# A change to a kernel

A Trainium2 kernel in Tile. Each change is traced through the code before it is run; then its result is given, and at the end why.

## The inputs

From the reference program:

~~~python
D_MODEL = 2048
BATCH = 1
SEQ = 512
DEPTH = 1
D_MIX = D_MODEL
NSA_HEADS = 16
NSA_KV_GROUPS = 4
NSA_REP = NSA_HEADS // NSA_KV_GROUPS
HEAD_DIM = 64
NSA_WIDTH = NSA_HEADS * HEAD_DIM
GMLP_WIDTH = D_MIX - NSA_WIDTH
GMLP_GROUPS = 8
GMLP_GROUP_DIM = GMLP_WIDTH // GMLP_GROUPS
GMLP_CHUNK = 128
CMP_BLOCK = 32
CMP_STRIDE = 16
CMP_HIDDEN = 256
SEL_BLOCK = 64
SEL_TOPK = 16
WINDOW = 512
Q_BLOCK = 128
N_BRANCH = 3
Q_COLS = NSA_WIDTH
KV_COLS = NSA_KV_GROUPS * HEAD_DIM
GATE_COLS = NSA_HEADS * N_BRANCH
IN_COLS = Q_COLS + 6 * KV_COLS + GATE_COLS + 2 * GMLP_WIDTH
D_FF = 5632
CONV_WIDTH = 3
NORM_EPS = 1e-6
LN_EPS = 1e-5
NEG_BIG = -1e30
SEL_BIG = 1e9
kernel_name = "hybrid_nsa_gmlp_convffn"
_drawn_inputs = setup_inputs
def setup_inputs(seed: int = 0) -> dict:
    key = jax.random.key(seed)
    ks = jax.random.split(key, 18)
    f32 = jnp.float32
    nrm = lambda k, shape, s: jax.random.normal(k, shape, f32) * s
    return {
        "x": nrm(ks[0], (BATCH, SEQ, D_MODEL), 1.0),
        "attn_norm_w": 1.0 + nrm(ks[1], (D_MODEL,), 0.02),
        "w_in": nrm(ks[2], (D_MODEL, IN_COLS), D_MODEL ** -0.5),
        "q_norm_w": 1.0 + nrm(ks[3], (HEAD_DIM,), 0.02),
        "k_norm_w": 1.0 + nrm(ks[4], (N_BRANCH, HEAD_DIM), 0.02),
        "cmp_pos": nrm(ks[5], (2, CMP_BLOCK, HEAD_DIM), 0.1),
        "cmp_w1": nrm(ks[6], (2, CMP_BLOCK * HEAD_DIM, CMP_HIDDEN), (CMP_BLOCK * HEAD_DIM) ** -0.5),
        "cmp_w2": nrm(ks[7], (2, CMP_HIDDEN, HEAD_DIM), CMP_HIDDEN ** -0.5),
        "gmlp_ln_w": 1.0 + nrm(ks[8], (GMLP_WIDTH,), 0.02),
        "gmlp_ln_b": nrm(ks[9], (GMLP_WIDTH,), 0.02),
        "spatial_w": nrm(ks[10], (GMLP_GROUPS, GMLP_CHUNK, GMLP_CHUNK), 0.5 * GMLP_CHUNK ** -0.5),
        "spatial_b": 1.0 + nrm(ks[11], (GMLP_GROUPS, GMLP_CHUNK), 0.1),
        "w_out": nrm(ks[12], (D_MIX, D_MODEL), D_MIX ** -0.5),
        "ffn_norm_w": 1.0 + nrm(ks[13], (D_MODEL,), 0.02),
        "w_up": nrm(ks[14], (D_MODEL, 2 * D_FF), D_MODEL ** -0.5),
        "conv_w": nrm(ks[15], (CONV_WIDTH, 2 * D_FF), CONV_WIDTH ** -0.5),
        "conv_b": nrm(ks[16], (2 * D_FF,), 0.02),
        "w_down": nrm(ks[17], (D_FF, D_MODEL), D_FF ** -0.5),
    }
def setup_inputs(seed=0):
    import zlib
    import numpy as np
    out = dict(_drawn_inputs(seed))
    spreads = {}
    factors = {'attn_norm_w': 4.316,
     'q_norm_w': 8.0,
     'k_norm_w': 8.0,
     'gmlp_ln_w': 8.0,
     'gmlp_ln_b': 8.0,
     'ffn_norm_w': 4.065,
     'conv_b': 4.262}
    for name, (base, spread) in spreads.items():
        noise = np.random.default_rng([zlib.crc32(name.encode()), seed]).standard_normal(out[name].shape)
        drawn = base * np.exp(spread * noise) if base else spread * noise
        out[name] = jnp.asarray(drawn.astype(out[name].dtype))
    for name, factor in factors.items():
        out[name] = (out[name] * factor).astype(out[name].dtype)
    return out
~~~

## The kernel

This version passes the check below. Parts that the changes do not touch are left out, as marked.

~~~python
from contextlib import ExitStack
import numpy as np
import concourse.bass as bass
import concourse.tile as tile
from concourse import mybir
from concourse.masks import make_identity
from concourse._compat import with_exitstack
F32 = mybir.dt.float32
F32R = mybir.dt.float32r
I32 = mybir.dt.int32
AF = mybir.ActivationFunctionType
ALU = mybir.AluOpType
PSUM = bass.MemoryType.PSUM
DRAM = bass.MemoryType.DRAM
P = 128
T = 512
D = 2048
KT = D // P
NH, NG, R, DH = 16, 4, 4, 64
NCMP, CS, CB = 31, 16, 32
FF = 5632
FT = FF // P
NEG = -1e34
FLOOR = -1e31
SLOPES = np.power(2.0, -8.0 * np.arange(1, NH + 1) / NH).astype(np.float32)
S1, S2, S3 = 368, 320, 384
FILL = (1, 4, 2, 1)
CHUNKS = (12, 12, 10, 10)
@with_exitstack
def layer(ctx: ExitStack, tc: tile.TileContext, xT, xtok, anw, fnw, w_kc, w_zv, w_zu, w_s1, w_s2, w_s3,
          w_q, cw1, cw2, cpos, qnw, knw, lnw, lnb, spw, spb, woa, wob, wu, wd, cv, dtab, ctab, out):
    nc = tc.nc
    V, A, G, TE = nc.vector, nc.scalar, nc.gpsimd, nc.tensor
    def pool(name, bufs=1, side=None, **kw):
        return tc.tile_pool(name=name, bufs=bufs, side=side, reuse_waits="tile", **kw)
    const = ctx.enter_context(pool("const"))
    ctx_b = ExitStack()
    ctx_g = ExitStack()
    acst = ctx_b.enter_context(pool("acst", side="right"))
    ident = const.tile([P, P], F32, name="ident")
    make_identity(nc, ident)
    ones = const.tile([P, 1], F32, name="ones")
    V.memset(ones, 1.0)
    anw_s = acst.tile([P, KT], F32, name="anw_s")
    nc.sync.dma_start(anw_s, anw)
    warm = const.tile([P, 1], F32, name="warm")
    A.activation(warm, ones, AF.Gelu_apprx_tanh)
    fnw_s = const.tile([P, KT], F32, name="fnw_s")
    G.dma_start(fnw_s, fnw)
    cv_s = const.tile([P, 2 * FT, 4], F32, name="cv_s")
    G.dma_start(cv_s, cv)
    qnw_s = acst.tile([P, NH, DH], F32, name="qnw_s")
# ... lines 53 to 55 left out
    dist = acst.tile([P, T], F32, name="dist")
    G.dma_start(dist, dtab)
    cdist = acst.tile([P, 4, 32], F32, name="cdist")
    G.dma_start(cdist, ctab)
    knw_s = acst.tile([P, 3, DH], F32, name="knw_s")
    for i in range(3):
        G.dma_start(knw_s[:, i], knw[i:i + 1].to_broadcast([P, DH]))
    cpos_s = acst.tile([P, 2, 16], F32, name="cpos_s")
    G.dma_start(cpos_s, cpos)
    gates = acst.tile([P, 4, 48], F32, name="gates")
    rstd = const.tile([P, 4], F32, name="rstd")
    rrow = const.tile([P, T], F32, name="rrow")
    small = ctx.enter_context(pool("small", 2))
    def rsqrt(dst, x):
        n = x.free_size() if hasattr(x, "free_size") else x.shape[-1]
        t = small.tile([P, 32], F32, tag="nt", name="nt")[:, :n]
        ti = small.tile([P, 32], I32, tag="nti", name="nti")[:, :n]
        y = small.tile([P, 32], F32, tag="ny", name="ny")[:, :n]
        V.tensor_scalar(ti, x.bitcast(I32), 1, None, op0=ALU.logical_shift_right)
        V.tensor_scalar(y.bitcast(I32), ti, -1.0, float(0x5F3759DF), op0=ALU.mult, op1=ALU.add)
        for i in range(3):
            V.tensor_tensor(t, x, y, op=ALU.mult)
            V.tensor_tensor(t, t, y, op=ALU.mult)
            V.tensor_scalar(t, t, -0.5, 1.5, op0=ALU.mult, op1=ALU.add)
            V.tensor_tensor(y if i < 2 else dst, y, t, op=ALU.mult)
    def mean_rsqrt(dst, ss, n, eps):
        m = small.tile([P, 32], F32, tag="nm", name="nm")[:, :ss.shape[-1]]
        V.tensor_scalar(m, ss, 1.0 / n, eps, op0=ALU.mult, op1=ALU.add)
        rsqrt(dst, m)
    wraw = ctx.enter_context(pool("wraw", 3))
    wsp = ctx.enter_context(pool("wsp", 3))
    chunks = []
    for j in range(8):
# ... lines 89 to 121 left out
    def load_next(parts=1):
        if len(raws) < len(chunks):
            ap, n = chunks[len(raws)]
            t = wraw.tile([P, 1024], F32, tag="wraw", name="wraw")[:, :n]
            for i in range(parts):
                s = slice(n * i // parts, n * (i + 1) // parts)
                nc.sync.dma_start(t[:, s], ap[:, s])
            raws.append((t, n))
    def split_part(t, n, hi, lo, j, parts, eng):
        s = slice(n * j // parts, n * (j + 1) // parts)
        A.copy(hi[:, s], t[:, s])
        eng.tensor_tensor(lo[:, s], t[:, s], hi[:, s].bitcast(F32), op=ALU.subtract)
    def split_next(parts=0):
        i = len(splits)
        if i < len(chunks):
# ... lines 137 to 139 left out
            hi = wsp.tile([P, 1024], F32R, tag="whi", name="whi")[:, :n]
            lo = wsp.tile([P, 1024], F32R, tag="wlo", name="wlo")[:, :n]
            if not parts:
                parts = 2 if i == 0 else 1
                for j in range(parts):
                    split_part(t, n, hi, lo, j, parts, V)
            splits.append((hi, lo))
            return t, n, hi, lo
    def next_w():
        i = st["i"]
        st["i"] += 1
        while len(splits) < min(i + 2, len(chunks)):
            split_next()
        return splits[i]
    pend = []
    def later(n, fn, *a):
        pend.append([n, fn, a])
    def tick():
        for e in list(pend):
            e[0] -= 1
            if e[0] <= 0:
                pend.remove(e)
                e[1](*e[2])
    def mm3(o, ah, al, bh, bl, start, stop):
        TE.matmul(o, ah, bh, start=start, stop=False)
        TE.matmul(o, ah, bl, start=False, stop=False)
        TE.matmul(o, al, bh, start=False, stop=stop)
    def panel_fm(banks, hs, nk, hook=None):
        for j in range(nk // 2):
            hi, lo = next_w()
            for c in range(4):
                for k in range(2):
                    kt = 2 * j + k
                    w = slice(k * 512 + c * 128, k * 512 + c * 128 + 128)
                    mm3(banks[c], hi[:, w], lo[:, w], hs[kt][0], hs[kt][1], kt == 0, kt == nk - 1)
            if hook:
                hook(j)
            tick()
    def panel_tm(banks, hs, n, hook=None):
        for j in range(8):
            hi, lo = next_w()
            for t in range(4):
                s = slice(t * 128, t * 128 + 128)
                for k in range(2):
                    kt = 2 * j + k
                    w = slice(k * n, k * n + n)
                    o = banks[t][:, :n]
                    TE.matmul(o, hs[kt][0][:, s], hi[:, w], start=kt == 0, stop=False)
                    TE.matmul(o, hs[kt][0][:, s], lo[:, w], start=False, stop=False)
                    TE.matmul(o, hs[kt][1][:, s], hi[:, w], start=False, stop=kt == 15)
            if hook:
                hook(j)
            tick()
    def split(dh, dl, x, eng=None):
        A.copy(dh, x)
        (eng or V).tensor_tensor(dl, x, dh.bitcast(F32), op=ALU.subtract)
    KC = [acst.tile([P, P], F32R, name=f"kc{i}") for i in range(2)]
    VC = acst.tile([32, NG, P], F32R, name="vc")
    dram = ctx.enter_context(pool("dram", space=DRAM))
    QD = [dram.tile([P, R * T], F32R, name=f"qd{g}") for g in range(NG)]
    KD = [dram.tile([P, NG, 4, 2, P], F32R, name=f"kd{i}") for i in range(2)]
    VD = [dram.tile([P, 1024], F32R, name=f"vd{g}") for g in range(NG)]
    AD = [dram.tile([P, 4, 4, P], F32R, name=f"ad{g}") for g in range(NG)]
    with pool("h") as hp, \
            pool("pan", space=PSUM) as pan, \
            pool("mis", 4, space=PSUM) as mis:
        def newpanel():
            return [pan.tile([P, T], F32, tag=f"pb{i}", name=f"pb{i}") for i in range(4)]
        def row_bcast():
            b = pan.tile([P, T], F32, tag="pb0", name="rowb")
            for t in range(4):
                TE.transpose(b[:, t * 128:(t + 1) * 128], rstd[:, t:t + 1].to_broadcast([P, P]), ident)
            A.copy(rrow, b)
        H = []
        for k in range(KT):
            H.append((hp.tile([P, T], F32R, name=f"hh{k}"), hp.tile([P, T], F32R, name=f"hl{k}")))
        gm = ExitStack()
        gm1 = gm.enter_context(pool("gm1"))
        v_s = gm1.tile([P, 4, 1024], F32, name="v_s")
        vsum = gm1.tile([P, 2, 4], F32, name="vsum")
        with pool("cmp") as cp, pool("xin", 3) as xin:
            banks = [mis.tile([P, T], F32, tag="misc", name=f"kv{i}") for i in range(4)]
            ssq = cp.tile([P, 4, 2], F32, name="ssq")
            def load_x(j):
                x2 = xin.tile([P, 2, T], F32, tag="x2", name="x2")
                for k in range(2):
                    nc.sync.dma_start(x2[:, k], xT[j, :, k * T:(k + 1) * T])
                    if j == 0 and k == 0:
                        load_next(2)
                if j == 0:
                    load_next()
                for k in range(2):
                    kt = 2 * j + k
                    A.activation(H[kt][0], x2[:, k], AF.Copy, scale=anw_s[:, kt:kt + 1])
                    V.scalar_tensor_tensor(H[kt][1], x2[:, k], anw_s[:, kt:kt + 1], H[kt][0].bitcast(F32),
                                           op0=ALU.mult, op1=ALU.subtract)
            def sumsq(i):
                t, hf = divmod(i, 2)
                xt = xin.tile([P, 1024], F32, tag="x2", name="xt")
                G.dma_start(xt, xtok[t * 128:(t + 1) * 128, hf * 1024:(hf + 1) * 1024])
                A.activation(xt, xt, AF.Square, accum_out=ssq[:, t, hf:hf + 1])
            load_x(0)
            load_x(1)
            def hook(j):
                if j + 2 < 8:
                    load_x(j + 2)
                if j == 0:
                    sumsq(7)
                if j < 7:
                    sumsq(j)
                if j == 7:
                    s4 = small.tile([P, 4], F32, name="s4")
                    V.tensor_tensor(s4, ssq[:, :, 0], ssq[:, :, 1], op=ALU.add)
                    mean_rsqrt(rstd, s4, D, 1e-6)
                    later(1, row_bcast)
            panel_fm(banks, H, KT, hook)
            BLK = [None, None]
            z = cp.tile([P, 16 * NG], F32, name="z")
            V.memset(z, 0.0)
            def blocks(v, banks):
                bh = cp.tile([P, 16, NG, 32], F32R, tag="bh", name="bh", bufs=2)
                bl = cp.tile([P, 16, NG, 32], F32R, tag="bl", name="bl", bufs=2)
                for b in (bh, bl):
                    V.tensor_copy(b[:, :, :, 31], z.rearrange("p (a b) -> p a b", a=16))
                for f in range(2):
                    raw = cp.tile([P, T], F32, tag="raw", name="raw", bufs=2)
                    V.tensor_tensor(raw, banks[2 * v + f], rrow, op=ALU.mult)
                    for gp in range(2):
                        g = 2 * f + gp
                        rg = cp.tile([P, T], F32, tag="rg", name="rg", bufs=2)
# ... lines 270 to 273 left out
                        bt = cp.tile([P, 2, 8, 31], F32, tag="bt", name="bt")
                        for i in range(2):
                            V.tensor_tensor(bt[:, i], rv[:, :, i:i + NCMP, 0],
                                            cpos_s[:, v, 8 * i:8 * i + 8].rearrange("p (l o) -> p l o", o=1)
                                            .to_broadcast([P, 8, NCMP]), op=ALU.add)
                        bt = bt.rearrange("p i l n -> p (i l) n")
                        A.copy(bh[:, :, g, :31], bt)
                        V.tensor_tensor(bl[:, :, g, :31], bt, bh[:, :, g, :31].bitcast(F32), op=ALU.subtract)
                BLK[v] = bh, bl
            for v in range(2):
                later(1 + v, blocks, v, banks)
            def compress(v):
                bh, bl = BLK[v]
                o = mis.tile([P, T], F32, tag="misc", name="co")[:, :256]
                for j in range(4):
                    hi, lo = next_w()
                    for k in range(4):
                        l2 = 4 * j + k
                        w = slice(k * 256, k * 256 + 256)
                        ah = bh[:, l2].rearrange("p g n -> p (g n)")
                        al = bl[:, l2].rearrange("p g n -> p (g n)")
                        TE.matmul(o, ah, hi[:, w], start=l2 == 0, stop=False)
                        TE.matmul(o, ah, lo[:, w], start=False, stop=False)
                        TE.matmul(o, al, hi[:, w], start=False, stop=l2 == 15)
                ge = cp.tile([P, 256], F32, tag="ge", name="ge", bufs=2)
                A.activation(ge, o, AF.Gelu_apprx_tanh)
                w2 = cp.tile([P, 2, DH], F32, tag="w2", name="w2")
                G.dma_start(w2, cw2[v].rearrange("p (k d) -> p k d", k=2))
                w2h = cp.tile([P, 2, DH], F32R, tag="w2h", name="w2h", bufs=2)
                w2l = cp.tile([P, 2, DH], F32R, tag="w2l", name="w2l", bufs=2)
                split(w2h, w2l, w2)
                later(1, compress2, v, ge, w2h, w2l)
            def compress2(v, ge, w2h, w2l):
                tb = mis.tile([P, T], F32, tag="misc", name="ct")
                for k in range(2):
                    TE.transpose(tb[:, k * 128:(k + 1) * 128], ge[:, k * 128:(k + 1) * 128], ident)
                gh = cp.tile([P, 256], F32R, tag="gh", name="gh")
                gl = cp.tile([P, 256], F32R, tag="gl", name="gl")
                split(gh, gl, tb[:, :256])
                later(1, compress3, v, gh, gl, w2h, w2l)
            def compress3(v, gh, gl, w2h, w2l):
                o2 = mis.tile([P, T], F32, tag="misc", name="co2")[:, :DH]
                for k in range(2):
                    s = slice(k * 128, k * 128 + 128)
                    TE.matmul(o2, gh[:, s], w2h[:, k], start=k == 0, stop=False)
                    TE.matmul(o2, gh[:, s], w2l[:, k], start=False, stop=False)
                    TE.matmul(o2, gl[:, s], w2h[:, k], start=False, stop=k == 1)
                if v == 0:
                    cs = small.tile([P, 1], F32, name="cs")
                    sq = cp.tile([P, DH], F32, tag="sq", name="sq")
                    A.activation(sq, o2, AF.Square, accum_out=cs)
                    cr = small.tile([P, 1], F32, name="cr")
                    mean_rsqrt(cr, cs, DH, 1e-6)
                    kd = cp.tile([P, 2, DH], F32, tag="kd", name="kd")
                    for i in range(2):
                        V.scalar_tensor_tensor(kd[:, i], o2, cr, knw_s[:, 0], op0=ALU.mult, op1=ALU.mult)
                    later(1, compress4, kd)
                else:
                    vt = cp.tile([P, P], F32R, tag="vt", name="vt")
                    split(vt[:, :DH], vt[:, DH:], o2)
                    for g in range(NG):
                        A.copy(VC[:, g], vt[g * 32:(g + 1) * 32].bitcast(F32))
            def compress4(kd):
                tk = mis.tile([P, T], F32, tag="misc", name="ctk")[:, :P]
                TE.transpose(tk, kd.rearrange("p a d -> p (a d)"), ident)
                split(KC[0], KC[1], tk)
            for p in range(2):
                banks = newpanel()
                panel_tm(banks, H, 512, lambda j: compress(p) if j == (5, 1)[p] else None)
                for t in range(4):
                    A.activation(v_s[:, t, p * 512:(p + 1) * 512], banks[t], AF.Gelu_apprx_tanh,
                                 scale=rstd[:, t:t + 1], accum_out=vsum[:, p, t:t + 1])
        bp = ctx_g.enter_context(pool("b", side="right"))
        BB = [[bp.tile([P, T], F32R, name=f"bb{f}_{i}") for i in range(2)] for f in range(8)]
        with pool("ln") as gp:
            lnw_s = gp.tile([P, 1024], F32, name="lnw_s")
            G.dma_start(lnw_s, lnw.to_broadcast([P, 1024]))
            lnb_s = gp.tile([P, 1024], F32, name="lnb_s")
            G.dma_start(lnb_s, lnb.to_broadcast([P, 1024]))
            mu = gp.tile([P, 4], F32, name="mu")
            nmu = gp.tile([P, 4], F32, name="nmu")
            vss = gp.tile([P, 4], F32, name="vss")
            vr = gp.tile([P, 4], F32, name="vr")
            V.tensor_tensor(mu, vsum[:, 0], vsum[:, 1], op=ALU.add)
            V.tensor_scalar(nmu, mu, -1.0 / 1024, None, op0=ALU.mult)
            V.tensor_scalar(mu, mu, 1.0 / 1024, None, op0=ALU.mult)
            for t in range(4):
                jk = gp.tile([P, 1024], F32, tag="jk", name="jk")
                A.activation(jk, v_s[:, t], AF.Square, bias=nmu[:, t:t + 1], accum_out=vss[:, t:t + 1])
            mean_rsqrt(vr, vss, 1024, 1e-5)
            for t in range(4):
                V.tensor_scalar(v_s[:, t], v_s[:, t], mu[:, t:t + 1], vr[:, t:t + 1], op0=ALU.subtract,
                                op1=ALU.mult)
                V.tensor_tensor(v_s[:, t], v_s[:, t], lnw_s, op=ALU.mult)
                V.tensor_tensor(v_s[:, t], v_s[:, t], lnb_s, op=ALU.add)
        with pool("gm2") as gp:
            spb_s = gp.tile([P, 8, P], F32, name="spb_s")
            G.dma_start(spb_s.rearrange("p g t -> p (g t)"), spb.to_broadcast([P, 1024]))
            wth = gp.tile([P, 8, P], F32R, name="wth")
            wtl = gp.tile([P, 8, P], F32R, name="wtl")
            for i in range(2):
                gs = slice(4 * i, 4 * i + 4)
                wt = gp.tile([P, 4, P], F32, tag="wt", name="wt")
# ... lines 377 to 380 left out
            vmix = gp.tile([P, 8, T], F32, name="vmix")
            def mix(g):
                vh = gp.tile([P, 4, P], F32R, tag="vh", name="vh", bufs=2)
                vl = gp.tile([P, 4, P], F32R, tag="vl", name="vl", bufs=2)
                split(vh, vl, v_s[:, :, g * 128:(g + 1) * 128])
                o = mis.tile([P, T], F32, tag="misc", name="mo")
                for n in range(4):
                    mm3(o[:, n * 128:(n + 1) * 128], vh[:, n], vl[:, n], wth[:, g], wtl[:, g], True, True)
                V.tensor_tensor(vmix[:, g].rearrange("p (n t) -> p n t", n=4), o.rearrange("p (n t) -> p n t", n=4),
                                spb_s[:, g:g + 1].to_broadcast([P, 4, P]), op=ALU.add)
            for p in range(2):
                banks = newpanel()
                def hook(j):
                    if p == 0 and j >= 4:
                        mix(2 * (j - 4))
                        mix(2 * (j - 4) + 1)
                panel_fm(banks, H, KT, hook)
                for c in range(4):
                    f = 4 * p + c
                    u = gp.tile([P, T], F32, tag="u", name="u", bufs=2)
# ... lines 401 to 405 left out
        def heads_norm(y, n, w):
            x, sq = y[:, :, 1], y[:, :, 0]
            ss = small.tile([P, 32], F32, tag="hss", name="hss")[:, :n]
            V.tensor_tensor(sq, x, x, op=ALU.mult)
            V.tensor_reduce(ss, sq, axis=mybir.AxisListType.X, op=ALU.add)
            r = small.tile([P, 32], F32, tag="hr", name="hr")[:, :n]
            mean_rsqrt(r, ss, DH, 1e-6)
            V.tensor_tensor(x, x, r.rearrange("p (n o) -> p n o", o=1).to_broadcast([P, n, DH]), op=ALU.mult)
            V.tensor_tensor(x, x, w, op=ALU.mult)
        def evac(tk, banks, n):
            ys = []
            for t in range(4):
                y = tk.tile([P, n, 2, DH], F32, tag="y", name="y", bufs=4)
                A.activation(y[:, :, 1], banks[t][:, :n * DH].rearrange("p (h d) -> p h d", d=DH), AF.Copy,
                             scale=rstd[:, t:t + 1])
                ys.append(y)
            return ys
        with pool("tokq") as tk:
            QT = [tk.tile([P, 4, T], F32R, name=f"qt{g}") for g in range(NG)]
            def queries(q, t, p):
                heads_norm(q, 8, qnw_s[:, p * 8:p * 8 + 8])
                A.copy(q[:, :, 0].bitcast(F32R), q[:, :, 1])
                V.tensor_tensor(q[:, :, 1], q[:, :, 1], q[:, :, 0], op=ALU.subtract)
            def queries_t(q, t, p):
                for gl in range(2):
                    o = mis.tile([P, T], F32, tag="misc", name="qo")
                    for r in range(R):
                        TE.transpose(o[:, r * 128:(r + 1) * 128], q[:, gl * 4 + r].rearrange("p a d -> p (a d)"),
                                     ident)
                    dst = QT[2 * p + gl][:, :, t * 128:(t + 1) * 128]
                    ov = o.rearrange("p (r c) -> p r c", r=R)
                    if gl:
                        A.copy(dst, ov)
                    else:
                        V.tensor_copy(dst, ov)
            def qsave(g):
                nc.sync.dma_start(QD[g].bitcast(F32), QT[g].rearrange("p r t -> p (r t)").bitcast(F32))
            for p in range(2):
                banks = newpanel()
                panel_tm(banks, H, 512)
                for t, y in enumerate(evac(tk, banks, 8)):
                    later(t + 1, queries, y, t, p)
                    later(t + 3, queries_t, y, t, p)
                for i in range(2):
                    later(7 + i, qsave, 2 * p + i)
            banks = newpanel()
            panel_tm(banks, H, S1)
        grp0 = ctx_g.enter_context(pool("grp0", side="right"))
        def group_tiles(pl):
            return (pl.tile([P, R, T], F32R, tag="qt", name="qt"),
                    [pl.tile([P, 4, 2, P], F32R, tag=f"k{i}", name=f"k{i}") for i in range(2)],
                    pl.tile([P, 4, 2, P], F32R, tag="vt", name="vt"))
        def load_q(g, t):
            G.dma_start(t[0].rearrange("p r t -> p (r t)"), QD[g])
        def load_k(g, t):
            for i in range(2):
                G.dma_start(t[1][i], KD[i][:, g])
        def load_v(g, t):
            G.dma_start(t[2].rearrange("p k b c -> p (k b c)"), VD[g])
        first = group_tiles(grp0)
        with pool("tok") as tk:
            VT = tk.tile([P, NG, 4, 2, P], F32R, name="vt")
            def vsplit(t, src, g0, n, br):
                dst = VT[:, g0:g0 + n, t, br]
                s = src.rearrange("p (g d) -> p g d", d=DH)
                A.activation(dst[:, :, :DH], s, AF.Copy, scale=rstd[:, t:t + 1])
                V.scalar_tensor_tensor(dst[:, :, DH:], s, rstd[:, t:t + 1], dst[:, :, :DH].bitcast(F32),
                                       op0=ALU.mult, op1=ALU.subtract)
            def keys(kd, t, br):
                heads_norm(kd, NG, knw_s[:, 1 + br:2 + br].to_broadcast([P, NG, DH]))
                A.copy(kd[:, :, 0], kd[:, :, 1])
            def keys_t(kd, t, br):
                o = mis.tile([P, T], F32, tag="misc", name="ko")
                for g in range(NG):
                    TE.transpose(o[:, g * 128:(g + 1) * 128], kd[:, g].rearrange("p a d -> p (a d)"), ident)
                kh, kl = [tk.tile([P, NG, P], F32R, tag=f"ks{i}", name=f"ks{i}", bufs=2) for i in range(2)]
                split(kh, kl, o.rearrange("p (g c) -> p g c", g=NG))
                G.dma_start(KD[0][:, :, t, br], kh)
                G.dma_start(KD[1][:, :, t, br], kl)
            for t, y in enumerate(evac(tk, banks, NG)):
                later(t + 1, keys, y, t, 0)
                later(t + 3, keys_t, y, t, 0)
            for t in range(4):
                A.activation(gates[:, t], banks[t][:, 256:304], AF.Copy, scale=rstd[:, t:t + 1])
                vsplit(t, banks[t][:, 304:368], 0, 1, 0)
            A.activation(gates, gates, AF.Tanh, scale=0.5)
            V.tensor_scalar(gates, gates, 0.5, 0.5, op0=ALU.mult, op1=ALU.add)
            banks = newpanel()
            panel_tm(banks, H, S2)
            for t, y in enumerate(evac(tk, banks, NG)):
                later(t + 1, keys, y, t, 1)
                later(t + 3, keys_t, y, t, 1)
            later(7, load_q, 0, first)
            later(7, load_k, 0, first)
            for t in range(4):
                vsplit(t, banks[t][:, 256:320], 1, 1, 0)
            banks = newpanel()
            panel_tm(banks, H, S3)
            for t in range(4):
                vsplit(t, banks[t][:, 0:128], 2, 2, 0)
                vsplit(t, banks[t][:, 128:384], 0, 4, 1)
            for g in range(NG):
                G.dma_start(VD[g], VT[:, g].rearrange("p k b c -> p (k b c)"))
                if g == 0:
                    load_v(0, first)
    res_p = ctx.enter_context(pool("res"))
    X1 = [res_p.tile([P, T], F32, name=f"x1_{f}") for f in range(KT)]
    with pool("att") as ap, pool("ps_s", 3, space=PSUM) as pss, pool("ps_t", 3, space=PSUM) as pst, \
            pool("ps_o", 1, space=PSUM) as pso, pool("ps_f", 1, space=PSUM) as psf:
        def load_group(g):
            t = group_tiles(ap if g % 2 else grp0)
            load_q(g, t)
            load_k(g, t)
            load_v(g, t)
            return t
        class Unit:
            def __init__(self, g, qb, grp):
                self.g, self.qb, self.grp = g, qb, grp
                self.nk = (qb + 1) * 128
                self.qs = slice(qb * 128, qb * 128 + 128)
            def start(self):
                qt = self.grp[0]
                self.mx = ap.tile([P, R, 4], F32, tag="mx", name="mx", bufs=2)
                self.sm = ap.tile([P, 3, R], F32, tag="sm", name="sm", bufs=2)
                self.mc = ap.tile([P, R], F32, tag="mc", name="mc", bufs=2)
                self.ps = ps = pss.tile([P, T], F32, tag="s", name="pc")[:, :128]
                for r in range(R):
                    for i in range(2):
                        TE.matmul(ps[:, r * 32:(r + 1) * 32], qt[:, r, self.qs], KC[i][:, g * 32:(g + 1) * 32],
                                  start=i == 0, stop=i == 1)
            def soft_c(self):
                g, qb, ps = self.g, self.qb, self.ps
                self.pc = pc = ap.tile([P, R, 32], F32, tag="pcs", name="pcs", bufs=2)
                for r in range(R):
                    V.tensor_tensor_reduce(out=pc[:, r], in0=ps[:, r * 32:(r + 1) * 32], in1=cdist[:, qb],
                                           scale=-float(SLOPES[g * 4 + r]), scalar=-FLOOR, op0=ALU.add, op1=ALU.min,
                                           accum_out=self.mc[:, r:r + 1])
                V.tensor_tensor(pc, self.mc.rearrange("p (r o) -> p r o", o=1).to_broadcast([P, R, 32]), pc,
                                op=ALU.subtract)
                A.activation(pc, pc, AF.Exp)
                V.tensor_reduce(self.sm[:, 0], pc, axis=mybir.AxisListType.X, op=ALU.add)
                self.pb = [ap.tile([P, R, T], F32, tag="pb", name="pb", bufs=4)[:, :, :self.nk] for _ in range(2)]
            def scores(self, r):
                qt, kt, vt = self.grp
                qb = self.qb
                self.s = []
                for b in range((qb + 2) // 2):
                    k0, k1 = 2 * b, min(2 * b + 2, qb + 1)
                    n = k1 - k0
                    s = pss.tile([P, T], F32, tag="s", name="s")[:, :n * 256]
                    for i in range(2):
                        TE.matmul(s, qt[:, r, self.qs], kt[i][:, k0:k1].rearrange("p k b c -> p (k b c)"),
                                  start=i == 0, stop=i == 1)
                    self.s.append(s.rearrange("p (k r c) -> p k r c", r=2, c=128))
            def soft(self, r):
                qb, pb = self.qb, self.pb
                nb = len(self.s)
                mx = self.mx[:, r]
                for b, sv in enumerate(self.s):
                    k0, k1 = 2 * b, min(2 * b + 2, qb + 1)
                    n = k1 - k0
                    c0 = T - self.nk + k0 * 128
                    for br in range(2):
                        V.tensor_tensor_reduce(
                            out=pb[br][:, r, k0 * 128:k1 * 128].rearrange("p (k c) -> p k c", c=128),
                            in0=sv[:, :, br], in1=dist[:, c0:c0 + n * 128].rearrange("p (k c) -> p k c", c=128),
                            scale=-float(SLOPES[self.g * 4 + r]), scalar=mx[:, 2 + br:3 + br] if b else 3e38,
                            op0=ALU.add, op1=ALU.min,
                            accum_out=mx[:, br:br + 1] if b == nb - 1 else mx[:, 2 + br:3 + br])
            def exp(self, r):
                pb, mx = self.pb, self.mx[:, r]
                for br in range(2):
                    A.activation(pb[br][:, r], pb[br][:, r], AF.Exp, bias=mx[:, br:br + 1], scale=-1.0,
                                 accum_out=self.sm[:, 1 + br, r:r + 1])
            def norm(self):
                g, qb, sm, pc = self.g, self.qb, self.sm, self.pc
# ... lines 582 to 587 left out
                for k in range(qb + 1):
                    for br in range(2):
                        t = self.pb[br][:, :, k * 128:(k + 1) * 128]
                        G.tensor_tensor(t, t, sm[:, 1 + br].rearrange("p (r o) -> p r o", o=1).to_broadcast([P, R, P]),
                                        op=ALU.mult)
                self.todo = [(32, [pc[:, r] for r in range(R)], VC[:, g])]
                for k in range(qb + 1):
                    for br in range(2):
                        self.todo.append((P, [self.pb[br][:, r, k * 128:(k + 1) * 128] for r in range(R)],
                                          self.grp[2][:, k, br]))
            def part(self, i):
                c = {3: (0, 1, 2, 3, 3), 5: (0, 1, 3, 4, 5), 7: (0, 1, 3, 5, 7), 9: (0, 1, 4, 7, 9)}[len(self.todo)]
                return range(c[i], c[i + 1])
            def flip(self, i):
                rows, srcs, vw = self.todo[i]
                pt = pst.tile([P, T], F32, tag="pt", name="pt")
                for r in range(R):
                    TE.transpose(pt[:rows, r * 128:(r + 1) * 128], srcs[r], ident)
                ph = ap.tile([P, T], F32R, tag="ph", name="ph", bufs=3)
                pl = ap.tile([P, T], F32R, tag="pl", name="pl", bufs=3)
                split(ph[:rows], pl[:rows], pt[:rows])
                self.todo[i] = rows, ph, pl, vw
            def values(self, i):
                rows, ph, pl, vw = self.todo[i]
                if i == 0:
                    self.o = pso.tile([P, T], F32, tag="o", name="o")
                TE.matmul(self.o, vw, ph[:rows], start=i == 0, stop=False)
                TE.matmul(self.o, vw, pl[:rows], start=False, stop=i == len(self.todo) - 1)
            def fold1(self):
                self.fo = ap.tile([P, T], F32, tag="fo", name="fo")
                A.copy(self.fo[64:128], self.o[64:128])
            def fold2(self):
                self.af = af = ap.tile([P, 2, P], F32, tag="af", name="af")
                ov = self.o.rearrange("p (f r c) -> p f r c", f=2, r=2)
                fv = self.fo.rearrange("p (f r c) -> p f r c", f=2, r=2)
                for r in range(2):
                    V.tensor_tensor(af[r * 64:(r + 1) * 64], ov[0:64, :, r], fv[64:128, :, r], op=ALU.add)
            def fold3(self):
                at = ap.tile([P, 4, P], F32R, tag="at", name="at", bufs=1)
                split(at[:, 0:2], at[:, 2:4], self.af)
                nc.sync.dma_start(AD[self.g][:, :, self.qb].bitcast(F32), at.bitcast(F32))
        def filler():
            for f in range(KT):
                nc.sync.dma_start(X1[f], xT[f // 2, :, (f % 2) * T:(f % 2 + 1) * T])
                bank = psf.tile([P, T], F32, tag="f", name="f")
                hi, lo = splits[st["i"]]
                st["i"] += 1
                nxt = split_next(2)
                for k in range(8):
                    if k in (1, 4):
                        split_part(*nxt, k // 4, 2, V if f == KT - 1 else G)
                    w = slice(k * 128, k * 128 + 128)
                    mm3(bank, hi[:, w], lo[:, w], BB[k][0], BB[k][1], k == 0, k == 7)
                    yield (X1[f], bank) if k == 7 else None
        fill = filler()
        def add(x):
            if x:
                V.tensor_tensor(x[0], x[1], x[0], op=ALU.add)
        def slot(u, r, n):
            cur = unit(u)
            old, part = (unit(u - 2), 3) if r == 0 else (unit(u - 1), r - 1)
            items = list(old.part(part)) if old else []
            for i in items[:2] if r != 1 else ():
                old.flip(i)
            done = unit(u - 2)
            if r == 1 and done:
                done.fold1()
            if cur:
                if r == 0:
                    cur.start()
                cur.scores(r)
            last = (cur, r - 1) if r else (unit(u - 1), 3)
            if last[0]:
                last[0].exp(last[1])
            x = None
            for _ in range(n):
                add(x)
                x = next(fill, None)
            if cur:
                if r == 0:
                    cur.soft_c()
                cur.soft(r)
            add(x)
            if r == 0 and unit(u - 1):
                unit(u - 1).norm()
# ... lines 673 to 676 left out
            if r == 1 and old:
                old.flip(0)
                return
            for i in items[2:]:
                old.flip(i)
# ... lines 682 to 685 left out
        def unit(u):
            return U[u] if 0 <= u < len(U) else None
        units = [(g, qb) for g in range(NG) for qb in range(4)]
        grps = [first] + [None] * 3
        U = []
        while len(splits) < st["i"] + 1:
            split_next()
        with tc.manual_schedule(engines={mybir.EngineType.SP, mybir.EngineType.PE, mybir.EngineType.DVE, mybir.EngineType.Activation}):
            for _ in range(8):
                add(next(fill))
            for u in range(len(units) + 2):
                if u < len(units):
                    g, qb = units[u]
                    U.append(Unit(g, qb, grps[g]))
                for r in range(R if u <= len(units) else 3):
                    slot(u, r, FILL[r] if u < 12 else FILL[r] // 2 + (r == 0))
                    if u < len(units) and qb == 1 and r == 2 and g + 1 < NG:
                        grps[g + 1] = load_group(g + 1)
            for x in fill:
                add(x)
    ctx_g.close()
    sacc = ctx.enter_context(pool("sacc")).tile([P, T], F32, name="sacc")
    with pool("ps1", 2, space=PSUM) as pan:
        def newpanel():
            return [pan.tile([P, T], F32, tag=f"pb{i}", name=f"pb{i}") for i in range(4)]
        xw = ctx.enter_context(pool("xw"))
        XW = [[xw.tile([P, T], F32R, name=f"x{i}{k}") for i in "hl"] for k in range(KT)]
        def ffn_in(k):
            xh, xl = XW[k]
            A.activation(xh, X1[k], AF.Copy, scale=fnw_s[:, k:k + 1])
            V.scalar_tensor_tensor(xl, X1[k], fnw_s[:, k:k + 1], xh.bitcast(F32), op0=ALU.mult, op1=ALU.subtract)
        with ctx_b, pool("a", side="right") as apool, pool("sq", 2) as sp:
            CAT = []
            for g in range(NG):
                t = apool.tile([P, 4, T], F32R, name=f"a{g}")
# ... lines 721 to 723 left out
            for p in range(4):
                banks = newpanel()
                panel_fm(banks, CAT, 8)
                for c in range(4):
# ... lines 728 to 731 left out
                    else:
                        sq = sp.tile([P, T], F32, tag="sq", name="sq")
# ... lines 734 to 736 left out
        with pool("g", 12) as gpool, pool("cv") as cvp:
            def rstd2(j):
                if j == 4:
                    b = pan.tile([P, T], F32, tag="pb0", name="sb")
                    for t in range(4):
                        TE.matmul(b[:, t:t + 1], sacc[:, t * 128:(t + 1) * 128], ones, start=True, stop=True)
                    mean_rsqrt(rstd, b[:, :4], D, 1e-6)
                if j == 6:
                    b = pan.tile([P, T], F32, tag="pb0", name="sb2")
                    for t in range(4):
                        TE.transpose(b[:, t * 128:(t + 1) * 128], rstd[:, t:t + 1].to_broadcast([P, P]), ident)
                    A.copy(rrow, b)
            HN = [cvp.tile([P, 2 + T], F32, name=f"hn{i}") for i in range(4)]
# ... lines 750 to 752 left out
            for ci, c in enumerate(CHUNKS):
                GT = []
                for p in range(f0 // 2, (f0 + c) // 2):
                    banks = newpanel()
                    panel_fm(banks, XW, KT, rstd2 if p == 0 else None)
                    for i in range(2):
                        f = 2 * p + i
                        y = []
                        for half in range(2):
# ... lines 762 to 764 left out
                            a = cvp.tile([P, T], F32, tag="ya", name="ya", bufs=3)
# ... lines 766 to 771 left out
                        gh = gpool.tile([P, T], F32R, tag="gh", name="gh")
                        gl = gpool.tile([P, T], F32R, tag="gl", name="gl")
# ... lines 774 to 784 left out
def _distance_tables():
    d = np.arange(128)[:, None] + 384 - np.arange(T)[None, :]
    t = np.arange(T).reshape(4, 128, 1).transpose(1, 0, 2)
    n = np.arange(32)
    c = t - (n * CS + 15.5)
    ok = (n * CS + CB - 1 <= t) & (n < NCMP)
    return np.where(d >= 0, -d, NEG).astype(np.float32), np.where(ok, -c, NEG).astype(np.float32)
def _layout(i):
    def panels(w, n):
        k, m = w.shape
        return w.reshape(k // 256, 2, P, m // n, n).transpose(3, 0, 2, 1, 4).reshape(m // n, k // 256, P, 2 * n)
# ... lines 796 to 828 left out
_INS = ["xT", "xtok", "anw", "fnw", "w_kc", "w_zv", "w_zu", "w_s1", "w_s2", "w_s3", "w_q", "cw1", "cw2", "cpos",
        "qnw", "knw", "lnw", "lnb", "spw", "spb", "woa", "wob", "wu", "wd", "cv", "dtab", "ctab"]
def build(nc, shapes):
    args = [nc.dram_tensor(f"in_{n}_dram", shapes[n], F32, kind="ExternalInput").ap() for n in _INS]
    args.append(nc.dram_tensor("out_0_dram", (KT, P, T), F32, kind="ExternalOutput").ap())
    with tile.TileContext(nc) as tc:
        layer(tc, *args)
def kernel(**inputs):
    import concourse.bacc as _bacc
    from concourse.bass_utils import run_bass_kernel_spmd as _run
    nc = _bacc.Bacc("TRN2", target_bir_lowering=False, num_devices=1)
    z = {k: np.ascontiguousarray(v) for k, v in _layout(inputs).items()}
    build(nc, {k: v.shape for k, v in z.items()})
    r = _run(nc, [{f"in_{n}_dram": z[n] for n in _INS}], core_ids=[0])
    o = r.results[0]["out_0_dram"]
    return np.ascontiguousarray(o.reshape(D, T).T).reshape(1, T, D)
~~~

## The check

Each version is built for the chip and then run in the instruction-level simulator with its race detector on. The run must end, and the outputs must be finite and agree with the reference within bounds. A version can fail by a data race, a semaphore race, a deadlock, NaN or inf, wrong values, a read of memory that it has not written, or a refusal by the build. The simulator fills memory that was never written with NaN and refuses most reads of bytes that still belong to an earlier tile. Tile gives a tile its slot at its first write; tiles of one tag take their slots in the order in which the code first writes them, while other ready work may be reordered; a deadlock over slots is found when the kernel is built. The race detector takes semaphore waits and drains, with what follows from them, as order. Queue order serves between TensorE's matmuls and transposes, except in the row-tile case below; on another engine it does not order a compute instruction's write after an earlier compute instruction's read, whatever the distance. It also counts as data races, when nothing orders them, two engines on one PSUM bank and 32-partition quadrant, reads included; two matmuls from different row tiles of one tiling mode into one bank and quadrant; and two Pool instructions in which different Q7 cores both read or both write the same 16 partitions, the cores being counted from each operand's start partition. A wait on an engine's compute instruction covers its earlier compute instructions. Most reads of SBUF or PSUM bytes last written under another tensor's name are refused, padding included.

## Change 1, to the kernel above

~~~diff
--- before.py
+++ after.py
@@ -42,7 +42,7 @@
     ones = const.tile([P, 1], F32, name="ones")
     V.memset(ones, 1.0)
     anw_s = acst.tile([P, KT], F32, name="anw_s")
-    nc.sync.dma_start(anw_s, anw)
+    G.dma_start(anw_s, anw)
     warm = const.tile([P, 1], F32, name="warm")
     A.activation(warm, ones, AF.Gelu_apprx_tanh)
     fnw_s = const.tile([P, KT], F32, name="fnw_s")
@@ -196,7 +196,7 @@
     KC = [acst.tile([P, P], F32R, name=f"kc{i}") for i in range(2)]
     VC = acst.tile([32, NG, P], F32R, name="vc")
     dram = ctx.enter_context(pool("dram", space=DRAM))
-    QD = [dram.tile([P, R * T], F32R, name=f"qd{g}") for g in range(NG)]
+    QD = [dram.tile([P, R, T], F32R, name=f"qd{g}") for g in range(NG)]
     KD = [dram.tile([P, NG, 4, 2, P], F32R, name=f"kd{i}") for i in range(2)]
     VD = [dram.tile([P, 1024], F32R, name=f"vd{g}") for g in range(NG)]
     AD = [dram.tile([P, 4, 4, P], F32R, name=f"ad{g}") for g in range(NG)]
@@ -206,7 +206,7 @@
         def newpanel():
             return [pan.tile([P, T], F32, tag=f"pb{i}", name=f"pb{i}") for i in range(4)]
         def row_bcast():
-            b = pan.tile([P, T], F32, tag="pb0", name="rowb")
+            b = pan.tile([P, T], F32, tag="pb3", name="rowb")
             for t in range(4):
                 TE.transpose(b[:, t * 128:(t + 1) * 128], rstd[:, t:t + 1].to_broadcast([P, P]), ident)
             A.copy(rrow, b)
@@ -235,7 +235,7 @@
                                            op0=ALU.mult, op1=ALU.subtract)
             def sumsq(i):
                 t, hf = divmod(i, 2)
-                xt = xin.tile([P, 1024], F32, tag="x2", name="xt")
+                xt = xin.tile([P, 1024], F32, tag="xt", name="xt", bufs=2)
                 G.dma_start(xt, xtok[t * 128:(t + 1) * 128, hf * 1024:(hf + 1) * 1024])
                 A.activation(xt, xt, AF.Square, accum_out=ssq[:, t, hf:hf + 1])
             load_x(0)
@@ -243,15 +243,7 @@
             def hook(j):
                 if j + 2 < 8:
                     load_x(j + 2)
-                if j == 0:
-                    sumsq(7)
-                if j < 7:
-                    sumsq(j)
-                if j == 7:
-                    s4 = small.tile([P, 4], F32, name="s4")
-                    V.tensor_tensor(s4, ssq[:, :, 0], ssq[:, :, 1], op=ALU.add)
-                    mean_rsqrt(rstd, s4, D, 1e-6)
-                    later(1, row_bcast)
+                sumsq(j)
             panel_fm(banks, H, KT, hook)
             BLK = [None, None]
             z = cp.tile([P, 16 * NG], F32, name="z")
@@ -280,6 +272,12 @@
                         A.copy(bh[:, :, g, :31], bt)
                         V.tensor_tensor(bl[:, :, g, :31], bt, bh[:, :, g, :31].bitcast(F32), op=ALU.subtract)
                 BLK[v] = bh, bl
+            def stat():
+                s4 = small.tile([P, 4], F32, name="s4")
+                V.tensor_tensor(s4, ssq[:, :, 0], ssq[:, :, 1], op=ALU.add)
+                mean_rsqrt(rstd, s4, D, 1e-6)
+            stat()
+            row_bcast()
             for v in range(2):
                 later(1 + v, blocks, v, banks)
             def compress(v):
@@ -420,8 +418,20 @@
                              scale=rstd[:, t:t + 1])
                 ys.append(y)
             return ys
+        grp0 = ctx_g.enter_context(pool("grp0", side="right"))
+        def group_tiles(pl):
+            return (pl.tile([P, R, T], F32R, tag="qt", name="qt"),
+                    [pl.tile([P, 4, 2, P], F32R, tag=f"k{i}", name=f"k{i}") for i in range(2)],
+                    pl.tile([P, 4, 2, P], F32R, tag="vt", name="vt"))
+        def load_q(g, t):
+            G.dma_start(t[0], QD[g])
+        def load_k(g, t):
+            for i in range(2):
+                G.dma_start(t[1][i], KD[i][:, g])
+        def load_v(g, t):
+            G.dma_start(t[2].rearrange("p k b c -> p (k b c)"), VD[g])
+        first = group_tiles(grp0)
         with pool("tokq") as tk:
-            QT = [tk.tile([P, 4, T], F32R, name=f"qt{g}") for g in range(NG)]
             def queries(q, t, p):
                 heads_norm(q, 8, qnw_s[:, p * 8:p * 8 + 8])
                 A.copy(q[:, :, 0].bitcast(F32R), q[:, :, 1])
@@ -432,42 +442,34 @@
                     for r in range(R):
                         TE.transpose(o[:, r * 128:(r + 1) * 128], q[:, gl * 4 + r].rearrange("p a d -> p (a d)"),
                                      ident)
-                    dst = QT[2 * p + gl][:, :, t * 128:(t + 1) * 128]
+                    g = 2 * p + gl
+                    dst = first[0][:, :, t * 128:(t + 1) * 128] if g == 0 else tk.tile([P, R, P], F32R, tag="qs",
+                                                                                     name="qs", bufs=4)
                     ov = o.rearrange("p (r c) -> p r c", r=R)
                     if gl:
                         A.copy(dst, ov)
                     else:
                         V.tensor_copy(dst, ov)
-            def qsave(g):
-                nc.sync.dma_start(QD[g].bitcast(F32), QT[g].rearrange("p r t -> p (r t)").bitcast(F32))
+                    if g:
+                        nc.sync.dma_start(QD[g][:, :, t * 128:(t + 1) * 128].bitcast(F32), dst.bitcast(F32))
             for p in range(2):
                 banks = newpanel()
                 panel_tm(banks, H, 512)
                 for t, y in enumerate(evac(tk, banks, 8)):
                     later(t + 1, queries, y, t, p)
                     later(t + 3, queries_t, y, t, p)
-                for i in range(2):
-                    later(7 + i, qsave, 2 * p + i)
             banks = newpanel()
             panel_tm(banks, H, S1)
-        grp0 = ctx_g.enter_context(pool("grp0", side="right"))
-        def group_tiles(pl):
-            return (pl.tile([P, R, T], F32R, tag="qt", name="qt"),
-                    [pl.tile([P, 4, 2, P], F32R, tag=f"k{i}", name=f"k{i}") for i in range(2)],
-                    pl.tile([P, 4, 2, P], F32R, tag="vt", name="vt"))
-        def load_q(g, t):
-            G.dma_start(t[0].rearrange("p r t -> p (r t)"), QD[g])
-        def load_k(g, t):
-            for i in range(2):
-                G.dma_start(t[1][i], KD[i][:, g])
-        def load_v(g, t):
-            G.dma_start(t[2].rearrange("p k b c -> p (k b c)"), VD[g])
-        first = group_tiles(grp0)
         with pool("tok") as tk:
-            VT = tk.tile([P, NG, 4, 2, P], F32R, name="vt")
+            VT = tk.tile([P, NG - 1, 4, 2, P], F32R, name="vt")
             def vsplit(t, src, g0, n, br):
-                dst = VT[:, g0:g0 + n, t, br]
                 s = src.rearrange("p (g d) -> p g d", d=DH)
+                if g0 == 0:
+                    vsplit1(t, first[2][:, t, br:br + 1], s[:, :1])
+                    g0, n, s = 1, n - 1, s[:, 1:]
+                if n:
+                    vsplit1(t, VT[:, g0 - 1:g0 - 1 + n, t, br], s)
+            def vsplit1(t, dst, s):
                 A.activation(dst[:, :, :DH], s, AF.Copy, scale=rstd[:, t:t + 1])
                 V.scalar_tensor_tensor(dst[:, :, DH:], s, rstd[:, t:t + 1], dst[:, :, :DH].bitcast(F32),
                                        op0=ALU.mult, op1=ALU.subtract)
@@ -480,8 +482,9 @@
                     TE.transpose(o[:, g * 128:(g + 1) * 128], kd[:, g].rearrange("p a d -> p (a d)"), ident)
                 kh, kl = [tk.tile([P, NG, P], F32R, tag=f"ks{i}", name=f"ks{i}", bufs=2) for i in range(2)]
                 split(kh, kl, o.rearrange("p (g c) -> p g c", g=NG))
-                G.dma_start(KD[0][:, :, t, br], kh)
-                G.dma_start(KD[1][:, :, t, br], kl)
+                for i, k in enumerate((kh, kl)):
+                    G.dma_start(KD[i][:, 1:, t, br], k[:, 1:])
+                    G.tensor_copy(first[1][i][:, t, br], k[:, 0].bitcast(F32))
             for t, y in enumerate(evac(tk, banks, NG)):
                 later(t + 1, keys, y, t, 0)
                 later(t + 3, keys_t, y, t, 0)
@@ -495,8 +498,6 @@
             for t, y in enumerate(evac(tk, banks, NG)):
                 later(t + 1, keys, y, t, 1)
                 later(t + 3, keys_t, y, t, 1)
-            later(7, load_q, 0, first)
-            later(7, load_k, 0, first)
             for t in range(4):
                 vsplit(t, banks[t][:, 256:320], 1, 1, 0)
             banks = newpanel()
@@ -504,10 +505,8 @@
             for t in range(4):
                 vsplit(t, banks[t][:, 0:128], 2, 2, 0)
                 vsplit(t, banks[t][:, 128:384], 0, 4, 1)
-            for g in range(NG):
-                G.dma_start(VD[g], VT[:, g].rearrange("p k b c -> p (k b c)"))
-                if g == 0:
-                    load_v(0, first)
+            for g in range(1, NG):
+                G.dma_start(VD[g], VT[:, g - 1].rearrange("p k b c -> p (k b c)"))
     res_p = ctx.enter_context(pool("res"))
     X1 = [res_p.tile([P, T], F32, name=f"x1_{f}") for f in range(KT)]
     with pool("att") as ap, pool("ps_s", 3, space=PSUM) as pss, pool("ps_t", 3, space=PSUM) as pst, \
~~~

### Trace

1. Hunks in order.
   - anw load: moved from the sync queue to the G queue; same tile `anw_s`.
   - `QD`: shape [P, R*T] becomes [P, R, T].
   - `row_bcast`: PSUM tag pb0 becomes pb3.
   - `sumsq`: tile moves from tag x2 to its own tag xt, bufs=2.
   - `hook`: calls `sumsq(j)` for each j; the statistic and broadcast leave it.
   - `stat()` and `row_bcast()` run after `panel_fm`.
   - `grp0`, `group_tiles`, the load helpers and `first` move before tokq; `load_q` drops its rearrange.
   - `QT` goes; group 0 queries go into `first[0]`, the others into qs tiles (bufs=4) and from there to QD.
   - `VT` has NG-1 groups; `vsplit` sends group 0 to `first[2]`.
   - `keys_t`: DMAs groups 1..3 and copies group 0 into `first[1]` on Pool.
   - The group 0 loads go; the VD loop runs over 1..3.

2. anw. `make_identity` and this DMA share the Pool queue. Its readers are `A.activation(H[kt][0], ..., scale=anw_s[...])` and the Vector op beside it, on the same tile, so Tile puts a completion wait in front of each. The data is unchanged.

3. Are all eight halves of `ssq` filled before they are read? j=0 writes t=0, hf=0; j=3 writes t=1, hf=1; j=7 writes t=3, hf=1. `panel_fm(banks, H, KT, hook)` has nk//2 = 8 trips, so every column is covered. `stat()` follows in code and reads all of `ssq`, a read-after-write that Tile tracks. The old order, 7 then 0..6, covered the same set.

4. Can the xin slots deadlock? x2 now serves `load_x` alone: loads 0 and 1, then load j+2 at hook j. Slot 0 is needed again by load 3, whose predecessor's readers are the two activations and two Vector ops already issued. xt has two slots; `sumsq(2)` waits for the Square of `sumsq(0)`, which depends only on its DMA. No cycle arises.

5. Space in the cmp phase, where xin gains 8192 bytes per partition.
   - const about 4128, acst 64+4096+2048+512+768+128+768+1024+2048 = 11456, small about 1728.
   - h 65536, wraw 12288, wsp 24576, gm1 16416.
   - cmp: bh and bl 32768, raw 4096, rg 4096, bt 1984, ge 2048, w2 512, w2h/w2l 2048, gh/gl 2048, sq 256, kd 512, vt 512, z 256, ssq 32, together 51168.
   - xin 12288+8192 = 20480.
   
   The total is 207776. The Trainium skill's SBUF page gives 224 KiB less 16 KiB of descriptor scratch, about 208 KiB, leaving about 5,000 bytes. `blocks` is partly left out; its printed tiles are all counted. The sum fits.

6. The pb3 broadcast. Before, `later(1, row_bcast)` at j=7 was run by the tick of that same trip, so it already ran at the end of the panel and before `later(1 + v, blocks, ...)`. Now it runs directly after `stat()`. Its bank is free: the kv banks are in tag misc, and pan has not been used before. The following `newpanel()` makes pb3 again; its first write waits for `A.copy(rrow, b)`, which depends only on the transposes. `rrow` is written before `blocks` reads it at the first ticks of the next panel. Order and banks hold.

7. Space and stack with grp0 open during tokq. grp0 is 8192+4096+4096+4096 = 20480. tokq loses QT (32768) and gains qs (4 x 2048 = 8192), a net fall of 4096 at that time. grp0 is right-sided, above b, and still belongs to `ctx_g`, so the closing order is unchanged. In tok, grp0 was already live and VT shrinks by 4096.

8. Query writes by hand. p=0, gl=0 gives g=0: Vector copies [P,4,128] into `first[0][:, :, t*128:...]` for t=0..3, filling 512 columns. p=0, gl=1 gives g=1: ScalarE copies into qs. p=1 gives g=2 on Vector and g=3 on ScalarE, both into qs. The DMA `QD[g][:, :, t * 128:(t + 1) * 128]` has shape [P,4,128] on both sides, both bitcast to F32. Could a qs slot be reused under a DMA in flight? The fifth qs write needs the release of the first tile, and that release depends on its DMA. Does `queries_t` run after tokq closes? Its largest delay is 3+3 = 6 ticks; `panel_tm(banks, H, S1)` is inside the with block and ticks eight times.

9. Who reads QD[0], KD[.][:, 0] and VD[0], which nothing writes now? `load_group` is called with g+1 from 1 to 3, and the three group 0 loads are removed. None is read. `load_q` is now `G.dma_start(t[0], QD[g])`, [P,4,512] to [P,4,512], F32R to F32R.

10. Values. `vsplit(t, banks[t][:, 304:368], 0, 1, 0)` has s [P,1,64]; `first[2][:, t, br:br + 1]` is [P,1,128], whose halves match. Then n = 0 and `if n:` skips the VT write. However, `s[:, 1:]` is evaluated on a size-1 dimension, giving a zero-length view. Is that refused? It reaches no instruction; whether slicing itself objects is not shown, so it remains a residual risk rather than a finding. The call with g0=1 writes VT index 0, that with g0=2 writes 1:3, and the br=1 call writes `first[2]` and VT 0:3 from `s[:, 1:]` of three heads. VD[g] from `VT[:, g - 1]` therefore carries the right group, and both br and all t are covered.

11. Keys. `KD[i][:, 1:, t, br]` is [P,3,128], as is `k[:, 1:]`. The Pool copy writes `first[1][i][:, t, br]`, [P,128], from `k[:, 0]`, SBUF to SBUF, so the PSUM bar on GpSimd does not apply. Its output tile is F32R and its input bits are already F32R values. Both operands start at partition 0, so each Q7 core stays on its own 16 partitions. The kh and kl slots release after both the DMA and the Pool copy. The br=1 `keys_t` calls end within tick 6 of the S3 panel, so all eight (t, br) blocks are filled before attention.

12. Reuse of `first`. The attention matmuls read these same tile objects, so their waits come from the Vector, ScalarE and Pool writers. `load_group(2)` takes grp0's tags, and its first writes wait on the release by all group 0 readers. That call comes at u=5, r=2. `slot` is partly left out, so the last group 0 value matmul is not visible, but neither it nor the call site is altered by the diff.

13. Weighing. No certain fault turned up on any schedule. The riskiest new access is the direct filling of `first[1]` by Pool, closed by Tile's tracking of that tile and by `G.tensor_copy(first[1][i][:, t, br], ...)` covering every block. The zero-length slice and the margin of about 5,000 bytes are the remaining doubts, and both would show as a build refusal. The forecast is that the version passes.

Verdict before the run: it passes the check (chance of passing: 82 in 100).

### Result

The version passed the check.

## Why change 1 passed

A near version deadlocked:

~~~text
DeadlockException: Deadlock detected!
Tile rowb_580 (needed by I-581, InstMatmult from kernel.py::211) is waiting for a slot of tag 'pb0' of pool 'pan' (bufs=1); all of that tag's slots are held by pb0_546.
Tile whi_855 (needed by I-857, InstTensorCopy from kernel.py::132) is waiting for a slot of tag 'whi' (without tag= or offset=, a tile's tag is its name) of pool 'wsp' (bufs=3); all of that tag's slots are held by whi_788, whi_819, whi_837.
Tile wraw_904 (needed by I-905, InstDMACopy from kernel.py::128) is waiting for a slot of tag 'wraw' (without tag= or offset=, a tile's tag is its name) of pool 'wraw' (bufs=3); all of that tag's slots are held by wraw_835, wraw_853, wraw_871.
[cut]
~~~

From that version to this one:

~~~diff
--- before.py
+++ after.py
@@ -207,5 +207,5 @@
             return [pan.tile([P, T], F32, tag=f"pb{i}", name=f"pb{i}") for i in range(4)]
         def row_bcast():
-            b = pan.tile([P, T], F32, tag="pb0", name="rowb")
+            b = pan.tile([P, T], F32, tag="pb3", name="rowb")
             for t in range(4):
                 TE.transpose(b[:, t * 128:(t + 1) * 128], rstd[:, t:t + 1].to_broadcast([P, P]), ident)
@@ -278,5 +278,5 @@
                 mean_rsqrt(rstd, s4, D, 1e-6)
             stat()
-            later(1, row_bcast)
+            row_bcast()
             for v in range(2):
                 later(1 + v, blocks, v, banks)
~~~

The place that could most easily have broken is the move of the row broadcast.

`stat()` and `row_bcast()` now run before the next `newpanel()` tiles are first written. `rowb` therefore takes its slot in pool `pan` (bufs=1) first, and `A.copy(rrow, b)` frees it after only the transposes.

The near version had `later(1, row_bcast)` after `panel_fm`. That call ran at the tick of trip j=0 of the first `panel_tm`, after the panel had written its own `pb0`. The message says that `rowb_580` waits for `pb0`, held by `pb0_546`.

The code closes the circle:
- `pb0_546` is freed only when the panel ends.
- At j=5 the panel calls `compress(0)`, which takes four weight chunks.
- Those matmuls need `blocks`, which reads `rrow`, which needs `rowb`.
- The stuck chunks likely hold the three `whi` slots that the message lists, and `wraw` backs up behind them.

The deciding rule comes from the task's slot statement and the message: a tile gets its slot at its first write, and tiles of one tag take slots in code order. In the original kernel the same `later(1, row_bcast)` stood in the hook at j == 7, so the tick of that trip ran it before `newpanel()`.

On a chip. No chip run of this version is shown, and a pass in the simulator leaves that open.

The trace in hindsight. Step 6 decided it: it placed `row_bcast()` directly after `stat()`, noted that `pan` had not been used before, and noted that the later first write waits only for `A.copy(rrow, b)`. It did not spell out the circle through `compress`.

The sums recount to 51168 for cmp, 207776 in total and about 5,000 spare, with small tiles padded to 32 bytes.

The pass settles the doubts of steps 5 and 10, the space and the zero-length `s[:, 1:]`. Step 13 named the Pool fill of `first[1]` as riskiest, while the near run failed at the broadcast. Step 2 took the engine of `make_identity` as given, and step 12 met left-out lines of `slot`.

To carry over. When a deferred call moves past a panel, find the tick that runs it and check whether its tile's tag, with bufs=1, is already held by a panel that cannot finish until that call's result is read.
